# A change to a kernel

A Trainium2 kernel in raw Bass for eight cores. Each change is traced through the code before it is run; then its result is given, and at the end why.

## The inputs

From the reference program:

~~~python
D_MODEL = 2048
BATCH = 8
SEQ = 2048
DEPTH = 4
CHUNK = 64
QBLK = 128
EPS = 1e-6
A_HEADS = 8
A_NOPE = 128
A_ROPE = 64
A_VDIM = 128
A_QLORA = 512
A_KVLORA = 256
ROPE_THETA = 10000.0
B_HEADS = 8
B_HDIM = 128
B_PREV = 8
B_BAND = (B_PREV + 1) * CHUNK
REL_CLIP = 128
SG_WIDTH = D_MODEL
SG_GROUPS = 8
SG_LEN = 128
A_WIDTH = A_HEADS * A_VDIM
B_WIDTH = B_HEADS * B_HDIM
AB_WIDTH = A_WIDTH + B_WIDTH
AB_IN = A_QLORA + A_KVLORA + A_ROPE + 3 * B_WIDTH + AB_WIDTH
N_EVEN = (DEPTH + 1) // 2
N_ODD = DEPTH // 2
kernel_name = "hybrid_mla_bandattn_gmlp_sandwich_adaln"
def setup_inputs(seed: int = 0) -> dict:
    key = jax.random.key(seed)
    ks = jax.random.split(key, 20)
    f32 = jnp.float32
    nrm = lambda k, shp, s: jax.random.normal(k, shp, f32) * s
    return {
        "x": nrm(ks[0], (BATCH, SEQ, D_MODEL), 1.0),
        "c": nrm(ks[1], (BATCH, D_MODEL), 1.0),
        "w_mod": nrm(ks[2], (DEPTH, D_MODEL, 3 * D_MODEL), 0.5 * D_MODEL ** -0.5),
        "b_mod": nrm(ks[3], (DEPTH, 3 * D_MODEL), 0.01),
        "g_pre": 1.0 + nrm(ks[4], (DEPTH, D_MODEL), 0.05),
        "g_post": 1.0 + nrm(ks[5], (DEPTH, D_MODEL), 0.05),
        "ab_w_in": nrm(ks[6], (N_EVEN, D_MODEL, AB_IN), D_MODEL ** -0.5),
        "a_g_q": 1.0 + nrm(ks[7], (N_EVEN, A_QLORA), 0.05),
        "a_w_uq": nrm(ks[8], (N_EVEN, A_QLORA, A_HEADS * (A_NOPE + A_ROPE)), A_QLORA ** -0.5),
        "a_g_kv": 1.0 + nrm(ks[9], (N_EVEN, A_KVLORA), 0.05),
        "a_w_ukv": nrm(ks[10], (N_EVEN, A_KVLORA, A_HEADS * (A_NOPE + A_VDIM)), A_KVLORA ** -0.5),
        "b_rel_bias": nrm(ks[11], (N_EVEN, B_HEADS, 2 * REL_CLIP + 1), 0.5),
        "ab_w_out": nrm(ks[12], (N_EVEN, AB_WIDTH, D_MODEL), AB_WIDTH ** -0.5),
        "sg_w_in": nrm(ks[13], (N_ODD, D_MODEL, 3 * SG_WIDTH), D_MODEL ** -0.5),
        "sg_ln_g": 1.0 + nrm(ks[14], (N_ODD, SG_WIDTH), 0.05),
        "sg_ln_b": nrm(ks[15], (N_ODD, SG_WIDTH), 0.01),
        "sg_w_s": nrm(ks[16], (N_ODD, SG_GROUPS, SG_LEN, SG_LEN), 0.5 * SG_LEN ** -0.5),
        "sg_b_s": 1.0 + nrm(ks[17], (N_ODD, SG_GROUPS, SG_LEN), 0.05),
        "sg_w_out": nrm(ks[18], (N_ODD, SG_WIDTH, D_MODEL), SG_WIDTH ** -0.5),
    }
~~~

## The kernel

This version passes the check below. Parts that the changes do not touch are left out, as marked.

~~~python
import numpy as np
from contextlib import ExitStack
import concourse.bass as bass
import concourse.mybir as mybir
from concourse.bass_utils import run_bass_kernel_spmd
F32 = mybir.dt.float32
BF16 = mybir.dt.bfloat16
AF = mybir.ActivationFunctionType
ALU = mybir.AluOpType
AX = mybir.AxisListType
S = 2048
D = 2048
# ... lines 13 to 15 left out
class Sema:
# ... lines 17 to 22 left out
    def up(self, key, by=1):
        self.n += by
        self.values[key] = self.n
        return by
    def also(self, key):
        self.values[key] = self.n
    def at(self, key):
        return self.values.get(key, 0) if self.first else self.values[key]
# ... lines 31 to 34 left out
    def wait_ge(self, sema, key, less=0):
        v = sema.at(key) - less
        if v > self.seen.get(sema.name, 0):
            self.seen[sema.name] = v
            self.e.wait_ge(sema.h, v)
class Banks:
# ... lines 41 to 44 left out
        self.sema = sema
        self.held = {}
    def put(self, b, key):
        old = self.held.get(b)
        self.held[b] = key
        self.of[key] = b
        if old is None or self.first:
            return self.sema["mm"], "start"
        return self.sema[self.out[old]], ("out", old)
    def at(self, key):
        return self.of.get(key, 0) if self.first else self.of[key]
    def taken(self, key, sema):
        self.out[key] = sema.name
        sema.also(("out", key))
class Slabs:
    def __init__(self):
        self.held = {}
    def put(self, buf, key):
        old = self.held.get(buf)
        self.held[buf] = key
        return "start" if old is None else ("done", old)
# ... lines 66 to 82 left out
SLAB = slab_plan()
MODS = {-1: [(0, 1), (0, 0)], 0: [(0, 2), (1, 1), (1, 0)], 1: [(1, 2), (2, 1), (2, 0)], 2: [(2, 2), (3, 1), (3, 0)], 3: [(3, 2)]}
MOD_STEPS = 18
IN_SLABS = (("bq0", "bq", 0, 832), ("bq1", "bq", 4, 1344), ("bk0", "bk", 0, 1856), ("bk1", "bk", 4, 2368),
# ... lines 87 to 93 stand in the diff
    j, k = divmod(s - 1, 11)
    return range(MOD_STEPS * j + 2 * k, MOD_STEPS * j + 2 * k + 2) if 0 <= j < len(MODS[stage]) and k < 9 else range(0)
MOD_FROM = 2
MOD_EVERY = 19
def odd_step(stage, k):
    j, s = divmod(k - MOD_FROM, MOD_EVERY)
    return MOD_STEPS * j + s if k >= MOD_FROM and j < len(MODS[stage]) and s < 16 else None
# ... lines 101 to 114 left out
def attn_items():
    items = []
    for p in range(8):
        for g in range(4):
            tiles = []
            if p < 4:
                for kt in range(4 * g + 4):
                    c0 = 0 if kt < 4 * g else (kt - 4 * g) * 128
                    tiles.append((p, g, kt, c0, 512 - c0, 8 if kt >= 4 * g else -1))
            else:
                for u in range(8):
                    if 4 * g - 4 + u >= 0:
                        c0 = 0 if u < 4 else 128 * (u - 4)
# ... lines 128 to 131 left out
ITEMS = attn_items()
PAIR_AT = [[it[0] for it in ITEMS].index(p) for p in range(8)]
LA = 3
TURN = 3
def score_banks():
    at = []
    side = 1
    for p, g, kt, c0, N, u, last, final in ITEMS:
# ... lines 140 to 167 left out
def program(tables):
    nc = bass.Bass("TRN2", target_bir_lowering=False)
    def din(name, shape, dt=F32):
        return nc.dram_tensor(name, list(shape), dt, kind="ExternalInput").ap()
    def dscr(name, shape, dt):
        return nc.dram_tensor(name, list(shape), dt).ap()
# ... lines 174 to 182 left out
    a_w_uq = din("a_w_uq", [2, 512, 1536])
# ... lines 184 to 187 left out
    crep = din("crep", [128, 16])
    ab_w_out = din("ab_w_out", [2, D, D])
    sg_w_in = din("sg_w_in", [2, D, 6144])
    lng_col = din("lng_col", [128, 32])
    lnb_col = din("lnb_col", [128, 32])
    sg_w_s = din("sg_w_s", [2, 8, 128, 128])
# ... lines 194 to 200 stand in the diff
    XB = dscr("XB", [S, D], F32)
# ... lines 202 to 208 stand in the diff
    BK = dscr("BK", [8, 128, S], BF16)
# ... lines 210 to 216 stand in the diff
            return es.enter_context(nc.sbuf_tensor(name, list(shape), dt))
        A = sb("A", [128, 16 * 2048], BF16)
        A3 = A[:].rearrange("p (k t) -> p k t", t=2048)
        AR = sb("AR", [128, 142 * 512], BF16)
        WB = [AR[:, 8192 * i:8192 * (i + 1)] for i in range(4)]
        V2 = AR[:, 32768:40960]
# ... lines 223 to 243 left out
        def H(i):
            return SL[i // 2][:, (i % 2) * 2048:(i % 2) * 2048 + 2048]
        def H32(i):
            return H(i).bitcast(F32)
        def Fs(j):
            return SL[j].bitcast(F32)
        def bank(b):
            return PS[:, b * 512:(b + 1) * 512]
        def mc(kind):
            return mcol[:, 16 * kind:16 * kind + 16]
        mrows = AR[0:32, 72400:72656].bitcast(F32)
        ident32 = AR[0:32, 72336:72400].bitcast(F32)
        def wview(key, nkc, ncols):
# ... lines 257 to 263 stand in the diff
            return AR[:, 69632 + 256 * (t % 2):69632 + 256 * (t % 2) + 256].bitcast(F32)
        rot = AR[:, 70144:70400].bitcast(F32)
        def vst(s):
            return AR[:, 65536 + 516 * s:65536 + 516 * s + 516].rearrange("p (h c) -> p h c", c=129)
# ... lines 268 to 275 left out
        def pair(p, what, n=4096):
# ... lines 277 to 280 left out
        def hqr(p):
            return pair(p, "qr").rearrange("p (h t) -> p h t", t=2048)
# ... lines 283 to 317 left out
        def sema(name):
            semas[name] = Sema(es, nc, name, tables)
            return semas[name]
        mm = sema("mm")
        mm.values["start"] = 0
        act_done = sema("act_done")
        dve_done = sema("dve_done")
        pool_done = sema("pool_done")
        ld_const = sema("ld_const")
        ld_ident = sema("ld_ident")
        ld_col = sema("ld_col")
        ld_w = [sema("ld_w%d" % i) for i in range(4)]
        ld_mod = [sema("ld_mod%d" % i) for i in range(7)]
        ld_blk = [sema("ld_blk%d" % i) for i in range(3)]
        ld_cst = [sema("ld_cst%d" % i) for i in range(2)]
        st_v = [sema("st_v%d" % i) for i in range(7)]
        ld_v = {2: sema("ld_v2"), 3: sema("ld_v3")}
        st_row = sema("st_row")
# ... lines 336 to 342 stand in the diff
        ld_bs = sema("ld_bs")
        st_ug = [sema("st_ug%d" % i) for i in range(3)]
        ld_ug = [sema("ld_ug%d" % i) for i in range(2)]
        banks = Banks(tables, semas)
        def w_sema(key):
            return ld_w[SLAB[key]]
        def block_in(stage, i):
            return ld_blk[i % 3] if stage % 2 == 1 and stage > 0 else ld_mod[i % mring(stage)]
        def eslot(key):
            name, l, i = key
            return i % 7 if name in ("va", "bv") else FM_AT.get((name, i), i % 4)
        def xbuf(n, t):
            return Fs(6) if n < 0 and t % 3 == 2 else Fs(3 + t % 3)
        def yrow(t):
            return Fs((1, 2, 6)[t % 3])
        def hring(n):
            return 4 if n < 0 else 3
# ... lines 360 to 366 stand in the diff
            def b6():
                turn["b6"] += 1
                return (turn["b6"] - 1) % 6
# ... lines 370 to 375 left out
            def nfm():
                turn["fm"] += 1
                return 4 * ((turn["fm"] - 1) % 2)
            def transposes(n, t):
                pe.wait_ge(dve_done, ("h", n, t))
                for q in range(2):
                    pe.wait_ge(*banks.put(6 + q, ("tr", n, t, q)))
                    tp = bank(6 + q).bitcast(BF16)
                    for j in range(8):
                        fc = 8 * q + j
                        ins = e.transpose(tp[:, j * 128:(j + 1) * 128], hrow(n, t)[:, fc * 128:(fc + 1) * 128], identb[:])
                    ins.then_inc(mm.h, mm.up(("tr", n, t, q)))
# ... lines 388 to 390 left out
            def out_stage(l):
                for u, (t, cg) in enumerate(OUT_UNITS):
# ... lines 393 to 402 left out
                    for kc in range(16):
                        ins = e.matmul(bank(b), A3[:, kc, t * 128:(t + 1) * 128], wv[:, kc, :], start=kc == 0, stop=kc == 15)
# ... lines 405 to 416 left out
            def fm_block(key, nkc, lhs, rhs):
                b0 = nfm()
                for tg in range(4):
                    pe.wait_ge(*banks.put(b0 + tg, key + (tg,)))
                for kc in range(nkc):
                    for tg in range(4):
                        ins = e.matmul(bank(b0 + tg), lhs(kc), rhs(kc, tg), start=kc == 0, stop=kc == nkc - 1)
                        if kc == nkc - 1:
                            ins.then_inc(mm.h, mm.up(key + (tg,)))
            def tokens_A(kc, tg):
                return A3[:, kc, tg * 512:(tg + 1) * 512]
            def start_sum(j):
# ... lines 429 to 431 left out
                for c in range(16):
                    ins = e.matmul(bank(j)[:, c:c + 1], macc(-1)[:, c * 128:(c + 1) * 128], onesf[:, 0:1], start=True, stop=True)
# ... lines 434 to 444 left out
            def lowrank_units(l, units):
                for t, name in units:
# ... lines 447 to 457 left out
                    for kc in range(16):
                        ins = e.matmul(bank(b)[:, 0:n], A3[:, kc, t * 128:(t + 1) * 128], wv[:, kc, :], start=kc == 0, stop=kc == 15)
# ... lines 460 to 463 left out
            def lowrank_turn(l, t):
# ... lines 465 to 468 left out
                pe.wait_ge(*banks.put(b, key))
                tp = bank(b).bitcast(BF16)
                for j in range(7):
                    ins = e.transpose(tp[:, j * 128:(j + 1) * 128], tq(t)[:, j * 128:(j + 1) * 128], identb[:])
                ins.then_inc(mm.h, mm.up(key))
# ... lines 474 to 490 left out
            def even_projection(l):
                lowrank(l)
                w = ("ukv", l)
                wkv = wview(w, 2, 2048)
                wkv4 = wkv.rearrange("p k (h c) -> p k h c", c=256)
# ... lines 496 to 502 stand in the diff
                                 lambda kc, tg: cn[:, 4 + kc, tg * 512:(tg + 1) * 512])
                    elif name == "va":
                        b0 = nfm()
                        for i in range(4 * h, 4 * h + 4):
                            t, half = i // 2, i % 2
                            b = b0 + i % 4
                            key = ("va", l, i)
                            pe.wait_ge(*banks.put(b, key))
                            for kc in range(2):
                                ins = e.matmul(bank(b), cn[:, 4 + kc, t * 128:(t + 1) * 128], wkv4[:, kc, 4 * half:4 * half + 4, 128:256],
                                               start=kc == 0, stop=kc == 1)
# ... lines 514 to 525 stand in the diff
                    w = (name, l)
                    wv = wview(w, 16, 512)
                    pe.wait_ge(w_sema(w), w)
                    if even_final(l, s) is not None:
                        mod_sum(l, even_final(l, s))
                    if fam in ("bq", "bk"):
                        cb = s % 4
                        fm_block((fam, l, blk0 + cb), 16, lambda kc: wv[:, kc, cb * 128:(cb + 1) * 128], tokens_A)
                    else:
                        for t in range(4 * (s % 4), 4 * (s % 4) + 4):
                            b = nb()
                            key = (fam, l, 16 * blk0 + t)
                            pe.wait_ge(*banks.put(b, key))
                            for kc in range(16):
                                ins = e.matmul(bank(b), A3[:, kc, t * 128:(t + 1) * 128], wv[:, kc, :], start=kc == 0, stop=kc == 15)
                            ins.then_inc(mm.h, mm.up(key))
                    if s % 4 == 3:
                        mm.also(("done", w))
            def attention(l):
                opened = {}
                for step in range(STEPS):
                    if step < len(ITEMS):
                        p, g, kt, c0, N, u, last, final = ITEMS[step]
                        q0 = g * 512 + c0
                        for k in range(SCORE_AT[step][1]):
                            pe.wait_ge(*banks.put(SCORE_AT[step][0] + k, ("s", l, step, k)))
                        ld = ld_pair[p % 2]
                        pe.wait_ge(ld["q"], (l, p))
                        pe.wait_ge(ld["k"], (l, p))
                        for h in range(2):
                            ins = e.matmul(sbank(step)[:, h, 0:N], hk(p)[:, h, kt * 128:(kt + 1) * 128], hq(p)[:, h, q0:q0 + N],
# ... lines 557 to 562 stand in the diff
                        ins.then_inc(mm.h, mm.up(("s", l, step)))
                    if LA <= step < len(ITEMS) + LA:
                        it = step - LA
                        p, g, kt, c0, N, u, last, final = ITEMS[it]
                        if u == 8 or 0 <= u < 4:
                            pe.wait_ge(pool_done, ("mask", l, it))
                        else:
                            pe.wait_ge(act_done, ("p", l, it))
                        pe.wait_ge(ld_pair[p % 2]["v"], (l, p))
                        for qt in range(c0 // 128, (c0 + N) // 128):
                            for h in range(2):
# ... lines 574 to 576 left out
                                if fresh:
                                    pe.wait_ge(*banks.put(ob, ("ob", l, p, g, ob)))
                                    opened[ob] = (p, g)
                                c = qt * 128 - c0
                                ins = e.matmul(regions(ob)[:, r % 3, :], pt(it)[:, h, c:c + 128], hv(p)[:, kt, h, :],
                                               start=fresh, stop=kt == 4 * g + qt, skip_group_check=True)
                        ins.then_inc(mm.h, mm.up(("pv", l, it)))
# ... lines 584 to 587 left out
                    if turned_at(step) is not None:
                        p, g = turned_at(step)
                        pe.wait_ge(pool_done, ("yg", l, p, g, 2))
                        pe.wait_ge(*banks.put(3, ("ytr", l, p, g)))
                        tp = bank(3).bitcast(BF16)
                        for h in range(2):
                            for qt in range(4):
                                ins = e.transpose(tp[:, (4 * h + qt) * 128:(4 * h + qt + 1) * 128], ytok(g)[:, qt, h, :], identb[:])
                        ins.then_inc(mm.h, mm.up(("ytr", l, p, g)))
            def odd_projection(l):
                tick = 0
                k = 0
                for fc in range(16):
                    cg, cb = fc // 4, fc % 4
                    for kind, tg in fc_units(fc):
# ... lines 603 to 610 left out
                        for kc in range(16):
                            ins = e.matmul(bank(b), wv[:, kc, cb * 128:(cb + 1) * 128], A3[:, kc, tg * 512:(tg + 1) * 512],
# ... lines 613 to 626 left out
            def spatial_turn(l):
                pe.wait_ge(dve_done, ("wsmask", l))
                for half in range(2):
# ... lines 630 to 632 left out
                    for j in range(4):
                        ins = e.matmul(bank(b)[:, j * 128:(j + 1) * 128], wsb[:, half * 4 + j, :], identb[:], start=True, stop=True)
# ... lines 635 to 881 left out
        def dve_program(e):
# ... lines 883 to 944 left out
            def take_fm(key):
                s = eslot(key)
                for tg in range(4):
                    if on_dve(key, tg):
                        k = key + (tg,)
                        dve.wait_ge(mm, k)
                        dve.wait_ge(st_e[s], key, less=16)
# ... lines 952 to 954 left out
            def mod_step(stage, i):
# ... lines 956 to 960 left out
                if k < 16:
                    if k == 0:
                        dve.wait_ge(act_done, "csF")
                        if j > 0 and stage < 0:
                            dve.wait_ge(mm, ("mcol", 0))
                        elif j > 0:
                            dve.wait_ge(st_row, MODS[stage][j - 1])
# ... lines 968 to 973 stand in the diff
                        e.scalar_tensor_tensor(acc, src, csF[:, k:k + 1], acc, ALU.mult, ALU.add
                                               ).then_inc(dve_done.h, dve_done.up(("mk", stage, j, k)))
            def start_scale():
                dve.wait_ge(mm, ("mcol", 0))
                e.tensor_tensor(mc(1), bank(0)[:, 0:16], first_t[:, 0:16], ALU.add).then_inc(dve_done.h, dve_done.up("scale"))
                banks.taken(("mcol", 0), dve_done)
# ... lines 980 to 982 left out
            def start_shift():
                dve.wait_ge(mm, ("mcol", 1))
                e.tensor_tensor(mc(0), bank(1)[:, 0:16], first_t[:, 16:32], ALU.add).then_inc(dve_done.h, dve_done.up("col0"))
                banks.taken(("mcol", 1), dve_done)
            def mod_finish(stage, j):
# ... lines 988 to 991 left out
                for c in range(4):
                    key = ("mod", l, kind, c)
                    dve.wait_ge(mm, ("mod", l, kind, 3))
                    e.tensor_tensor(acc[:, c * 512:(c + 1) * 512], bank(banks.at(key))[0:1, :], mblock(stage, i)[0:1, c * 512:(c + 1) * 512],
                                    ALU.add).then_inc(dve_done.h, dve_done.up(("mk", stage, j, 16)))
# ... lines 997 to 1005 left out
                else:
                    e.tensor_tensor(acc, acc, mblock(stage, i + 1)[0:1, :], ALU.mult).then_inc(dve_done.h, dve_done.up(("mk", stage, j, 17)))
                dve_done.also(("row", l, kind))
            def lowrank(l, t):
# ... lines 1010 to 1016 left out
                e.tensor_tensor(rot, kv[:, 256:384], cst(t), ALU.mult).then_inc(dve_done.h, dve_done.up(("erot", l, t)))
                dve.wait_ge(dve_done, ("erec", l, t))
                e.tensor_scalar(tq(t)[:, 512:768], kv[:, 0:256], est[:, c + 5:c + 6], None, ALU.mult
# ... lines 1020 to 1027 stand in the diff
                key = ("etr", l, t)
                tp = bank(banks.at(key)).bitcast(BF16)
                dve.wait_ge(mm, key)
                if l > 0:
                    dve.wait_ge(dve_done, ("h", l - 1, 15))
                for k0, n, g_t, g0 in ((0, 4, gq_t, i * 4), (4, 2, gkv_t, i * 2)):
                    e.tensor_tensor(cn[:, k0:k0 + n, t * 128:(t + 1) * 128],
                                    tp[:, k0 * 128:(k0 + n) * 128].rearrange("p (k t) -> p k t", t=128),
                                    g_t[:, g0:g0 + n].unsqueeze(2).broadcast_to([128, n, 128]), ALU.mult
# ... lines 1037 to 1052 stand in the diff
                    dve.wait_ge(mm, key)
                    dve.wait_ge(st_v[s], key, less=16)
                    e.tensor_copy(vst(s)[:, :, 0:128], bank(banks.at(key)).rearrange("p (h c) -> p h c", c=128)
                                  ).then_inc(dve_done.h, dve_done.up(("e", key)))
                    banks.taken(key, dve_done)
            def turned_key(l):
                wv1 = wview(("kv", l), 16, 384)
                dve.wait_ge(w_sema(("kv", l)), ("kv", l))
# ... lines 1061 to 1063 left out
            def even_projection(l):
# ... lines 1065 to 1084 left out
                lowrank_take(l, 15)
                ones = AR[:, 65536:65536 + 3612].rearrange("p (h c) -> p h c", c=129)[:, :, 128:129]
                dve.wait_ge(mm, ("tr", l - 1, 14, 1))
# ... lines 1088 to 1098 stand in the diff
                    elif name == "va":
# ... lines 1100 to 1106 stand in the diff
                        mod_finish(l, even_final(l, s))
                    if fam in ("bq", "bk"):
                        take_fm((fam, l, blk0 + s % 4))
                    elif fam == "bv":
                        for t in range(4 * (s % 4), 4 * (s % 4) + 4):
                            take_values(("bv", l, 16 * blk0 + t))
                    for i in even_slot(l, s):
                        mod_step(l, i)
            def attention(l):
                for step in range(STEPS):
# ... lines 1117 to 1123 left out
                    if step < len(ITEMS):
                        p, g, kt, c0, N, u, last, final = ITEMS[step]
                        if 3 <= u < 8:
                            nb_, b0 = (min(256, N), 0) if u >= 4 else (128, 256)
                            dve.wait_ge(mm, ("s", l, step))
                            dve.wait_ge(dve_done, ("bt", l, p))
                            e.tensor_tensor(sbank(step)[:, :, 0:nb_], sbank(step)[:, :, 0:nb_], bt(p)[:, :, b0:b0 + nb_], ALU.add
                                            ).then_inc(dve_done.h, dve_done.up(("bias", l, step)))
# ... lines 1132 to 1273 left out
        def pool_program(e):
            pool = Engine(e)
            slabs = Slabs()
            def slab(key):
                kind, l = key[0], key[1]
                i = l // 2
                b = SLAB[key]
                pool.wait_ge(mm, slabs.put(b, key))
                def load(src, nkc, ncols, width=None):
                    view = WB[b][:, 0:nkc * (width or ncols)].rearrange("p (k c) -> p k c", c=width or ncols)
                    e.dma_start(out=view[:, :, 0:ncols], in_=src.rearrange("(k p) c -> p k c", p=128)
                                ).then_inc(ld_w[b].h, ld_w[b].up(key, 16))
                if kind == "q":
                    load(ab_w_in[i][:, 0:512], 16, 512)
                elif kind == "kv":
                    load(ab_w_in[i][:, 512:832], 16, 320, 384)
# ... lines 1290 to 1298 stand in the diff
                    load((ab_w_out if l % 2 == 0 else sg_w_out)[i][:, cg * 512:(cg + 1) * 512], 16, 512)
                elif kind in ("u", "g", "v"):
                    c0 = {"u": 0, "v": 2048, "g": 4096}[kind] + key[2] * 512
                    load(sg_w_in[i][:, c0:c0 + 512], 16, 512)
                else:
                    c0 = [col for name, fam, blk0, col in IN_SLABS if name == kind][0]
                    load(ab_w_in[i][:, c0:c0 + 512], 16, 512)
# ... lines 1306 to 1316 left out
            def mod_block(stage, i):
# ... lines 1318 to 1327 left out
                elif k == 16:
                    e.dma_start(out=mblock(stage, i)[0:1, :], in_=b_mod[l:l + 1, kind * 2048:(kind + 1) * 2048]
                                ).then_inc(sem_.h, sem_.up((stage, i), 16))
                else:
# ... lines 1332 to 1342 stand in the diff
                slab((IN_SLABS[3][0], l))
                for s in range(-1, 40):
                    for i in even_slot(l, s + 1):
                        if i >= 3:
# ... lines 1347 to 1356 stand in the diff
                            pool.wait_ge(pool_done, prev)
                            prev = None
                        if u == 8:
                            pool.wait_ge(act_done, ("p", l, step))
                            e.memset(pt(step)[64:128, :, 0:64], 0.0).then_inc(pool_done.h, pool_done.up(("mask", l, step)))
                            mask = ("mask", l, step)
                        elif 0 <= u < 4:
                            pool.wait_ge(act_done, ("p", l, step))
                            e.memset(pt(step)[0:64, :, N - 64:N], 0.0).then_inc(pool_done.h, pool_done.up(("mask", l, step)))
                            mask = ("mask", l, step)
                        if p == 7 and g == 0 and last:
                            pool.wait_ge(mm, ("pair", l, 5))
                            slab(("out", l, 1))
                            slab(("out", l, 2))
                    if step >= LA and closes(ITEMS[step - LA]) is not None:
                        p, g = ITEMS[step - LA][0:2]
                        ob = closes(ITEMS[step - LA])
                        r0, r1 = 3 * ob, min(3 * ob + 3, 8)
                        prev = ("yg", l, p, g, ob)
                        pool.wait_ge(pool_done, mask)
                        if p == 0 and g == 0:
                            pool.wait_ge(st_e[1], ("gt", l, 61))
                            pool.wait_ge(st_e[2], ("gt", l, 62))
# ... lines 1380 to 1433 left out
        def sp_program(e):
# ... lines 1435 to 1465 left out
            def load_x(n, t):
                if n >= 1:
                    sp.wait_ge(st_x[t % 3], (n - 1, t))
# ... lines 1469 to 1471 left out
            def load_cst(l, t):
                if t >= 2:
                    sp.wait_ge(dve_done, ("erot", l, t - 2))
                e.dma_start(out=cst(t), in_=ropect[t * 128:(t + 1) * 128, :]).then_inc(ld_cst[t % 2].h, ld_cst[t % 2].up((l, t), 16))
# ... lines 1476 to 1485 stand in the diff
                sp.wait_ge(done, ("e", key))
                c = AR[:, 65536 + 516 * s:65536 + 516 * s + 516]
                e.dma_start(out=dst[t * 128:(t + 1) * 128, half * 516:(half + 1) * 516], in_=c).then_inc(st_v[s].h, st_v[s].up(key, 16))
            def even_projection(l):
                if l > 0:
                    for t in range(16):
                        load_cst(l, t)
                    sp.wait_ge(st_x[1], (l - 1, 13))
                    sp.wait_ge(act_done, ("x2", l - 1, 13))
# ... lines 1495 to 1505 stand in the diff
                    name, fam, blk0, c0 = IN_SLABS[s // 4]
                    if even_final(l, s) is not None:
                        mod_row(*MODS[l][even_final(l, s)])
                    if fam in ("bq", "bk"):
                        store_fm((fam, l, blk0 + s % 4))
                    for t in range(4 * (s % 4), 4 * (s % 4) + 4):
                        if fam == "bv":
                            store_values(("bv", l, 16 * blk0 + t), BV, t, blk0)
                        elif fam == "gt":
# ... lines 1515 to 1517 left out
                            e.dma_start(out=GT[t * 128:(t + 1) * 128, blk0 * 512:(blk0 + 1) * 512], in_=H(12 + k)[:, 0:512]
                                        ).then_inc(st_e[k].h, st_e[k].up(key, 16))
# ... lines 1520 to 1522 left out
            def stored(key):
                sem_ = st_v if key[0] in ("va", "bv") else st_e
                sp.wait_ge(sem_[eslot(key)], key)
            def pair_loads(l, p):
                ld = ld_pair[p % 2]
                h = 2 * p if p < 4 else 2 * p - 8
                names = ("qn", "kn", "va") if p < 4 else ("bq", "bk", "bv")
                src_q, src_k, src_v = (QN, KN, VA) if p < 4 else (BQ, BK, BV)
                if p >= 2:
                    sp.wait_ge(mm, ("pair", l, p - 2))
                    sp.wait_ge(pool_done, ("yg", l, p - 2, 3, 2))
# ... lines 1534 to 1540 stand in the diff
                    sp.wait_ge(mm, ("done", ("gt3", l)))
                if p >= 4:
                    e.dma_start(out=bt(p)[:, :, 0:256], in_=tb4[l // 2, h:h + 2].rearrange("h p c -> p h c")
                                ).then_inc(ld["b"].h, ld["b"].up((l, p), 16))
                    e.dma_start(out=bt(p)[:, :, 256:384], in_=tb3[l // 2, h:h + 2].rearrange("h p c -> p h c")
                                ).then_inc(ld["b"].h, ld["b"].up((l, p), 16))
                for i in range(2):
                    stored((names[0], l, h + i))
                    stored((names[1], l, h + i))
                e.dma_start(out=hq(p), in_=src_q[h:h + 2].rearrange("h p t -> p h t")).then_inc(ld["q"].h, ld["q"].up((l, p), 16))
                e.dma_start(out=hk(p), in_=src_k[h:h + 2].rearrange("h p t -> p h t")).then_inc(ld["k"].h, ld["k"].up((l, p), 16))
                for i in range(25, 32):
                    stored((names[2], l, i))
# ... lines 1554 to 1567 stand in the diff
                            ).then_inc(ld["g"].h, ld["g"].up((l, p), 16))
            def attention(l):
                for p in range(2, 8):
                    pair_loads(l, p)
            def out_stage(l):
                if l + 1 < DEPTH:
                    columns(l + 1)
                if l % 2 == 0:
                    sp.wait_ge(mm, ("pair", l, 6))
                    sp.wait_ge(pool_done, ("yg", l, 6, 3, 2))
# ... lines 1578 to 1582 left out
                else:
# ... lines 1584 to 1587 left out
                    sp.wait_ge(pool_done, ("sp", l, 15, 3))
# ... lines 1589 to 1679 left out
def _host_inputs(inputs, b):
# ... lines 1681 to 1684 left out
        return np.ascontiguousarray(np.asarray(v, dtype=f).reshape(-1, 128).T)
    def cols(m):
        return np.ascontiguousarray(np.concatenate([col(m[l]) for l in range(m.shape[0])], axis=1))
# ... lines 1688 to 1695 left out
    tb3 = np.empty((2, 8, 128, 128), dtype=f)
    tb3[:, :, 0:64, :] = TB[:, :, :, 128:256]
    tb3[:, :, 64:128, :] = TB[:, :, :, 64:192]
    crep = np.ascontiguousarray(np.broadcast_to(tab[:, :, 256].reshape(1, 16), (128, 16)), dtype=f)
    half = 32
# ... lines 1701 to 1706 stand in the diff
        "x": x, "ccol": col(c), "first_col": first,
        "w_mod": inputs["w_mod"], "b_mod": inputs["b_mod"],
        "g_pre": inputs["g_pre"], "g_post": inputs["g_post"],
        "ab_w_in": inputs["ab_w_in"], "gq_col": cols(np.asarray(inputs["a_g_q"])), "a_w_uq": inputs["a_w_uq"],
        "gkv_col": cols(np.asarray(inputs["a_g_kv"])), "a_w_ukv": inputs["a_w_ukv"],
# ... lines 1712 to 1718 stand in the diff
def kernel(**inputs):
    inputs = {k: np.asarray(v) for k, v in inputs.items()}
    if DEPTH not in _NC:
# ... lines 1722 to 1735 left out
~~~

## The check

Each version is built for the chip and then run in the instruction-level simulator with its race detector on. The run must end, and the outputs must be finite and agree with the reference within bounds. A version can fail by a data race, a semaphore race, a deadlock, NaN or inf, wrong values, a read of memory that it has not written, or a refusal by the build. The simulator fills memory that was never written with NaN and refuses most reads of bytes that still belong to an earlier tile.

## Change 1, to the kernel above

~~~diff
--- before.py
+++ after.py
@@ -87,7 +87,9 @@
             ("bv0", "bv", 0, 2880), ("bv1", "bv", 1, 3392),
             ("gt0", "gt", 0, 3904), ("gt1", "gt", 1, 4416), ("gt2", "gt", 2, 4928), ("gt3", "gt", 3, 5440))
 HEAD_ORDER = [(name, h) for h in range(8) for name in ("kn", "va", "qn", "qr")]
-FM_AT = {it: k % 4 for k, it in enumerate([it for it in HEAD_ORDER if it[0] != "va"])}
+FM_AT = {it: k % 4 for k, it in enumerate([it for it in HEAD_ORDER if it[0] in ("kn", "qn")])}
+def rotary_units(h):
+    return ((2 * h + i, (2 * h + i) // 4, (2 * h + i) % 4) for i in range(2))
 def mod_steps(stage):
     return 16 if stage < 0 else MOD_STEPS
 def even_slot(stage, s):
@@ -194,7 +196,7 @@
     sg_b_s = din("sg_b_s", [2, 1024])
     sg_w_out = din("sg_w_out", [2, D, D])
     ident_d = din("ident", [128, 128])
-    ropecs = din("ropecs", [128, S])
+    ropecs = din("ropecs", [4, 128, 1024])
     ropect = din("ropect", [S, 128])
     out = nc.dram_tensor("out", [S, D], F32, kind="ExternalOutput").ap()
     XA = dscr("XA", [S, D], F32)
@@ -202,7 +204,7 @@
     X = {-1: x_in, 0: XB, 1: XA, 2: XB, 3: out}
     MROW = dscr("MROW", [12, D], F32)
     QN = dscr("QN", [8, 128, S], BF16)
-    QR = dscr("QR", [8, 128, S], BF16)
+    QR = dscr("QR", [4, 128, S], BF16)
     KN = dscr("KN", [8, 128, S], BF16)
     VA = dscr("VA", [S, 8 * 129], BF16)
     BQ = dscr("BQ", [8, 128, S], BF16)
@@ -210,7 +212,7 @@
     BV = dscr("BV", [S, 8 * 129], BF16)
     GT = dscr("GT", [S, D], BF16)
     UG = dscr("UG", [16, 128, S], BF16)
-    FM_DST = {"kn": KN, "qn": QN, "qr": QR, "bq": BQ, "bk": BK}
+    FM_DST = {"kn": KN, "qn": QN, "bq": BQ, "bk": BK}
     es = ExitStack()
     with es:
         def sb(name, shape, dt):
@@ -257,7 +259,15 @@
             return WB[SLAB[key]][:, 0:nkc * ncols].rearrange("p (k c) -> p k c", c=ncols)
         cn = AR[:, 32768:32768 + 6 * 2048].rearrange("p (k t) -> p k t", t=2048)
         KR = AR[:, 53280:55328]
-        CS = Fs(4)
+        def cs(tg):
+            return AR[:, 49152 + 2048 * (tg % 2):51200 + 2048 * (tg % 2)].bitcast(F32).rearrange("p (k t) -> p k t", t=512)
+        def turned(n):
+            return AR[:, 45056 + 2048 * (n % 2):47104 + 2048 * (n % 2)].bitcast(F32).rearrange("p (k t) -> p k t", t=512)
+        def qslot(n):
+            return AR[:, 55328 + 512 * (n % 3):55840 + 512 * (n % 3)]
+        def uq_views(l):
+            w = WB[SLAB[("uq", l)]]
+            return w[:, 0:6144], w[:, 6144:8192]
         def tq(t):
             return AR[:, 55328 + 896 * (t % 2):55328 + 896 * (t % 2) + 896]
         def cst(t):
@@ -336,7 +346,8 @@
         ld_rep = sema("ld_rep")
         ld_x = [sema("ld_x%d" % i) for i in range(3)]
         st_x = [sema("st_x%d" % i) for i in range(3)]
-        ld_cs = sema("ld_cs")
+        ld_cs = [sema("ld_cs%d" % i) for i in range(2)]
+        st_q = [sema("st_q%d" % i) for i in range(3)]
         st_e = [sema("st_e%d" % i) for i in range(4)]
         ld_pair = [{n: sema("ld_%s%d" % (n, p)) for n in ("q", "qr", "k", "v", "g", "b")} for p in range(2)]
         ld_ws = sema("ld_ws")
@@ -360,7 +371,7 @@
         def hrow(n, t):
             return (HB[0], HB[1], H(14), H(15))[t % 4] if n < 0 else (HB[0], HB[1], H(15))[t % 3]
         def on_dve(key, part):
-            return part % 2 == 0
+            return part % 2 == 0 and key[0] != "va"
         def pe_program(e):
             pe = Engine(e)
             turn = {"b6": 0, "nb": 0, "fm": 0, "lr": 0}
@@ -496,7 +507,8 @@
                 pe.wait_ge(w_sema(w), w)
                 pe.wait_ge(dve_done, ("ecn", l, 15))
                 wuq = ("uq", l)
-                wq4 = WB[SLAB[wuq]].rearrange("p (k h c) -> p k h c", k=4, c=256)
+                wq4 = uq_views(l)[0].rearrange("p (k h c) -> p k h c", k=4, c=192)
+                wr4 = uq_views(l)[1].rearrange("p (k j c) -> p k j c", k=4, c=128)
                 for name, h in HEAD_ORDER:
                     if name == "kn":
                         fm_block(("kn", l, h), 2, lambda kc: wkv[:, kc, h * 256:h * 256 + 128],
@@ -514,12 +526,20 @@
                             ins.then_inc(mm.h, mm.up(key))
                         if h == 7:
                             mm.also(("done", w))
+                    elif name == "qn":
+                        pe.wait_ge(w_sema(wuq), wuq)
+                        fm_block((name, l, h), 4, lambda kc: wq4[:, kc, h, 0:128],
+                                 lambda kc, tg: cn[:, kc, tg * 512:(tg + 1) * 512])
                     else:
-                        c0 = 0 if name == "qn" else 128
-                        pe.wait_ge(w_sema(wuq), wuq)
                         pe.wait_ge(dve_done, ("uqrot", l))
-                        fm_block((name, l, h), 4, lambda kc: wq4[:, kc, h, c0:c0 + 128],
-                                 lambda kc, tg: cn[:, kc, tg * 512:(tg + 1) * 512])
+                        b0 = nfm()
+                        for n, tg, j in rotary_units(h):
+                            key = ("qr", l, n)
+                            b = b0 + n % 2
+                            pe.wait_ge(*banks.put(b, key))
+                            for kc in range(4):
+                                ins = e.matmul(bank(b), wr4[:, kc, j, :], cn[:, kc, tg * 512:(tg + 1) * 512], start=kc == 0, stop=kc == 3)
+                            ins.then_inc(mm.h, mm.up(key))
                 mm.also(("done", wuq))
                 for s in range(40):
                     name, fam, blk0, c0 = IN_SLABS[s // 4]
@@ -557,6 +577,7 @@
                                            start=True, stop=p >= 4)
                         if p < 4:
                             pe.wait_ge(ld["qr"], (l, p))
+                            pe.wait_ge(pool_done, ("qz", l, p))
                             for h in range(2):
                                 ins = e.matmul(sbank(step)[:, h, 0:N], KR[:, kt * 128:(kt + 1) * 128], hqr(p)[:, h, q0:q0 + N],
                                                start=False, stop=True)
@@ -968,6 +989,8 @@
                         elif stage > 0:
                             dve.wait_ge(st_x[0], (stage - 1, 15))
                             dve.wait_ge(act_done, ("x2", stage - 1, 15))
+                        if j == 0 and stage >= 0 and stage % 2 == 0:
+                            dve.wait_ge(pool_done, ("e", ("qr", stage, 15)))
                         e.tensor_scalar(acc, src, csF[:, 0:1], None, ALU.mult).then_inc(dve_done.h, dve_done.up(("mk", stage, j, 0)))
                     else:
                         dve.wait_ge(dve_done, ("mk", stage, j, k - 1))
@@ -1020,8 +1043,9 @@
                                 ).then_inc(dve_done.h, dve_done.up(("ekvn", l, t)))
                 banks.taken(("ekv", l, t), dve_done)
                 dve.wait_ge(dve_done, ("erot", l, t))
-                half = [rot[:, 64 * k:64 * k + 64].unsqueeze(1).broadcast_to([128, 2, 64]) for k in range(2)]
-                e.tensor_tensor(tq(t)[:, 768:896].rearrange("p (r c) -> p r c", c=64), half[0], half[1], ALU.add
+                half = [rot[:, 64 * k:64 * k + 64].rearrange("p (x c) -> p x c", c=32).unsqueeze(2).broadcast_to([128, 2, 2, 32])
+                        for k in range(2)]
+                e.tensor_tensor(tq(t)[:, 768:896].rearrange("p (x r c) -> p x r c", x=2, r=2), half[0], half[1], ALU.add
                                 ).then_inc(dve_done.h, dve_done.up(("tqk", l, t)))
             def lowrank_take(l, t):
                 i = l // 2
@@ -1037,16 +1061,22 @@
                                     ).then_inc(dve_done.h, dve_done.up(("ecn", l, t)))
                 e.tensor_copy(KR[:, t * 128:(t + 1) * 128], tp[:, 768:896]).then_inc(dve_done.h, dve_done.up(("kr", l, t)))
                 banks.taken(key, dve_done)
-            def take_rotary(key):
-                s = eslot(key)
-                for tg in range(4):
-                    k = key + (tg,)
-                    dve.wait_ge(mm, k)
-                    dve.wait_ge(ld_cs, key[1])
-                    dve.wait_ge(st_e[s], key, less=16)
-                    e.tensor_tensor(H(12 + s)[:, tg * 512:(tg + 1) * 512], bank(banks.at(k)), CS[:, tg * 512:(tg + 1) * 512], ALU.mult
-                                    ).then_inc(dve_done.h, dve_done.up(("e", k)))
-                    banks.taken(k, dve_done)
+            def take_rotary(l, n, tg):
+                key = ("qr", l, n)
+                raw = bank(banks.at(key))
+                cos, sin = cs(tg)[:, 0, :], cs(tg)[:, 1, :]
+                t = turned(n)
+                dve.wait_ge(mm, key)
+                dve.wait_ge(ld_cs[tg % 2], (l, tg))
+                if n >= 2:
+                    dve.wait_ge(pool_done, ("e", ("qr", l, n - 2)))
+                elif l > 0:
+                    dve.wait_ge(st_x[0], (l - 1, 15))
+                    dve.wait_ge(act_done, ("x2", l - 1, 15))
+                e.tensor_tensor(t[:, 0, :], raw, cos, ALU.mult).then_inc(dve_done.h, dve_done.up(("qt", l, n)))
+                e.tensor_tensor(t[0:64, 1, :], raw[64:128, :], sin[64:128, :], ALU.mult).then_inc(dve_done.h, dve_done.up(("qt", l, n)))
+                e.tensor_tensor(t[64:128, 1, :], raw[0:64, :], sin[0:64, :], ALU.mult).then_inc(dve_done.h, dve_done.up(("qt", l, n)))
+                banks.taken(key, dve_done)
             def take_values(key):
                 if on_dve(key, key[2]):
                     s = eslot(key)
@@ -1088,11 +1118,12 @@
                 dve.wait_ge(mm, ("tr", l - 1, 15, 1))
                 e.memset(ones, 1.0).then_inc(dve_done.h, dve_done.up(("vones", l)))
                 dve.wait_ge(dve_done, ("vones", l))
-                wq4 = WB[SLAB[("uq", l)]].rearrange("p (k h c) -> p k h c", k=4, c=256)
+                wq = uq_views(l)[0].rearrange("p (kj hh c) -> p kj hh c", hh=2, c=192)
+                wr = uq_views(l)[1].rearrange("p (kj x hh c) -> p kj x hh c", x=2, hh=2, c=32)
                 dve.wait_ge(w_sema(("uq", l)), ("uq", l))
-                e.tensor_scalar(wq4[:, :, :, 192:224], wq4[:, :, :, 160:192], -1.0, None, ALU.mult
-                                ).then_inc(dve_done.h, dve_done.up(("uqrot", l)))
-                e.tensor_copy(wq4[:, :, :, 224:256], wq4[:, :, :, 128:160]).then_inc(dve_done.h, dve_done.up(("uqrot", l)))
+                for x in range(2):
+                    e.tensor_copy(wr[:, :, x, :, :], wq[:, :, :, 128 + 32 * x:160 + 32 * x]
+                                  ).then_inc(dve_done.h, dve_done.up(("uqrot", l)))
                 for name, h in HEAD_ORDER:
                     if name == "kn":
                         take_fm(("kn", l, h))
@@ -1100,7 +1131,8 @@
                         for i in range(4 * h, 4 * h + 4):
                             take_values(("va", l, i))
                     elif name == "qr":
-                        take_rotary(("qr", l, h))
+                        for n, tg, j in rotary_units(h):
+                            take_rotary(l, n, tg)
                 for s in range(40):
                     name, fam, blk0, c0 = IN_SLABS[s // 4]
                     if even_final(l, s) is not None:
@@ -1290,9 +1322,9 @@
                 elif kind == "ukv":
                     load(a_w_ukv[i], 2, 2048)
                 elif kind == "uq":
-                    wq4 = WB[b].rearrange("p (k h c) -> p k h c", k=4, c=256)
+                    wq4 = uq_views(l)[0].rearrange("p (k h c) -> p k h c", k=4, c=192)
                     for kc in range(4):
-                        e.dma_start(out=wq4[:, kc, :, 0:192], in_=a_w_uq[i, kc * 128:(kc + 1) * 128, :].rearrange("p (h c) -> p h c", c=192)
+                        e.dma_start(out=wq4[:, kc, :, :], in_=a_w_uq[i, kc * 128:(kc + 1) * 128, :].rearrange("p (h c) -> p h c", c=192)
                                     ).then_inc(ld_w[b].h, ld_w[b].up(key, 16))
                 elif kind == "out":
                     cg = key[2]
@@ -1332,11 +1364,22 @@
                     e.dma_start(out=mblock(stage, i)[0:1, :], in_=(g_post if kind == 2 else g_pre)[l:l + 1, :]
                                 ).then_inc(sem_.h, sem_.up((stage, i), 16))
             def even_projection(l):
-                pool.wait_ge(mm, ("va", l, 7))
-                slab((IN_SLABS[0][0], l))
-                pool.wait_ge(mm, ("va", l, 19))
-                slab((IN_SLABS[1][0], l))
-                slab((IN_SLABS[2][0], l))
+                for h in range(8):
+                    if h == 1:
+                        pool.wait_ge(mm, ("va", l, 7))
+                        slab((IN_SLABS[0][0], l))
+                    if h == 4:
+                        pool.wait_ge(mm, ("va", l, 19))
+                        slab((IN_SLABS[1][0], l))
+                        slab((IN_SLABS[2][0], l))
+                    for n, tg, j in rotary_units(h):
+                        pool.wait_ge(dve_done, ("qt", l, n))
+                        if n >= 3:
+                            pool.wait_ge(st_q[n % 3], (l, n - 3))
+                        else:
+                            pool.wait_ge(mm, ("etr", l, 15))
+                        e.tensor_tensor(qslot(n), turned(n)[:, 0, :], turned(n)[:, 1, :], ALU.add
+                                        ).then_inc(pool_done.h, pool_done.up(("e", ("qr", l, n))))
                 pool.wait_ge(mm, ("done", ("uq", l)))
                 for i in range(3):
                     mod_block(l, i)
@@ -1347,10 +1390,27 @@
                             mod_block(l, i)
                     if s % 4 == 2 and s // 4 + 4 < 10:
                         slab((IN_SLABS[s // 4 + 4][0], l))
+                pool.wait_ge(st_row, MODS[l][-1])
+                clear_rotary(l, 0)
+            def clear_rotary(l, p):
+                for x in range(2):
+                    for hh in range(2):
+                        r0 = 64 * x + 32 * (1 - hh)
+                        e.memset(hqr(p)[r0:r0 + 32, hh, :], 0.0).then_inc(pool_done.h, pool_done.up(("qz", l, p)))
             def attention(l):
                 slab(("out", l, 0))
                 prev = None
                 for step in range(len(ITEMS) + LA):
+                    for p in range(1, 4):
+                        if step == PAIR_AT[p - 1] + 28:
+                            if p == 1:
+                                for k in range(4):
+                                    pool.wait_ge(st_e[k], ("gt", l, 60 + k))
+                                for i in range(25, 32):
+                                    pool.wait_ge(st_v[eslot(("bv", l, i))], ("bv", l, i))
+                            else:
+                                pool.wait_ge(mm, ("pair", l, p - 2))
+                            clear_rotary(l, p)
                     if step < len(ITEMS):
                         p, g, kt, c0, N, u, last, final = ITEMS[step]
                         if (u == 8 or 0 <= u < 4) and prev is not None:
@@ -1476,10 +1536,17 @@
             def store_fm(key):
                 s = eslot(key)
                 if key[0] != "qn":
-                    sp.wait_ge(dve_done, ("e", key + (3 if key[0] == "qr" else 2,)))
-                if key[0] != "qr":
-                    sp.wait_ge(act_done, ("e", key + (3,)))
+                    sp.wait_ge(dve_done, ("e", key + (2,)))
+                sp.wait_ge(act_done, ("e", key + (3,)))
                 e.dma_start(out=FM_DST[key[0]][key[2]], in_=H(12 + s)).then_inc(st_e[s].h, st_e[s].up(key, 16))
+            def load_cs(l, tg):
+                if tg >= 2:
+                    sp.wait_ge(dve_done, ("qt", l, 4 * tg - 5))
+                e.dma_start(out=cs(tg).rearrange("p k t -> p (k t)"), in_=ropecs[tg]
+                            ).then_inc(ld_cs[tg % 2].h, ld_cs[tg % 2].up((l, tg), 16))
+            def store_rotary(l, n, tg, j):
+                sp.wait_ge(pool_done, ("e", ("qr", l, n)))
+                e.dma_start(out=QR[j, :, tg * 512:(tg + 1) * 512], in_=qslot(n)).then_inc(st_q[n % 3].h, st_q[n % 3].up((l, n), 16))
             def store_values(key, dst, t, half):
                 s = eslot(key)
                 done = dve_done if on_dve(key, key[2]) else act_done
@@ -1495,11 +1562,17 @@
                     sp.wait_ge(dve_done, ("h", l - 1, 13))
                 else:
                     sp.wait_ge(dve_done, ("h", -1, 13))
-                e.dma_start(out=CS, in_=ropecs[:, :]).then_inc(ld_cs.h, ld_cs.up(l, 16))
+                load_cs(l, 0)
+                load_cs(l, 1)
                 for name, h in HEAD_ORDER:
                     if name == "va":
                         for i in range(4 * h, 4 * h + 4):
                             store_values(("va", l, i), VA, i // 2, i % 2)
+                    elif name == "qr":
+                        for n, tg, j in rotary_units(h):
+                            store_rotary(l, n, tg, j)
+                            if n in (3, 7):
+                                load_cs(l, tg + 2)
                     else:
                         store_fm((name, l, h))
                 for s in range(40):
@@ -1534,7 +1607,9 @@
                 elif p == 0:
                     sp.wait_ge(st_row, MODS[l][-1])
                     sp.wait_ge(mm, ("done", ("uq", l)))
-                    sp.wait_ge(dve_done, ("e", ("qr", l, 7, 3)))
+                    sp.wait_ge(pool_done, ("e", ("qr", l, 15)))
+                    for n in (13, 14, 15):
+                        sp.wait_ge(st_q[n % 3], (l, n))
                 else:
                     sp.wait_ge(mm, ("done", ("gt2", l)))
                 if p == 7:
@@ -1554,14 +1629,15 @@
                 e.dma_start(out=hv(p).rearrange("p t h c -> p t (h c)"), in_=src_v[:, h * 129:h * 129 + 258].rearrange("(t p) c -> p t c", p=128)
                             ).then_inc(ld["v"].h, ld["v"].up((l, p), 16))
                 if p < 4:
-                    for i in range(2):
-                        stored(("qr", l, h + i))
                     if p == 1:
                         for i in range(60, 64):
                             stored(("gt", l, i))
                         for i in range(25, 32):
                             stored(("bv", l, i))
-                    e.dma_start(out=hqr(p), in_=QR[h:h + 2].rearrange("h p t -> p h t")).then_inc(ld["qr"].h, ld["qr"].up((l, p), 16))
+                    for x in range(2):
+                        for hh in range(2):
+                            r0 = 64 * x + 32 * hh
+                            e.dma_start(out=hqr(p)[r0:r0 + 32, hh, :], in_=QR[p, r0:r0 + 32, :]).then_inc(ld["qr"].h, ld["qr"].up((l, p), 16))
                 for i in range(4):
                     stored(("gt", l, 16 * (p // 2) + 12 + i))
                 e.dma_start(out=hg(p).rearrange("p t h c -> p t (h c)"), in_=GT[:, p * 256:(p + 1) * 256].rearrange("(t p) c -> p t c", p=128)
@@ -1701,6 +1777,8 @@
     freqs = (10000.0 ** (-np.arange(half, dtype=f) / f(half))).astype(f)
     ang = (np.arange(S, dtype=f)[None, :] * freqs[:, None]).astype(f)
     cs = np.concatenate([np.cos(ang), np.cos(ang), np.sin(ang), np.sin(ang)], 0).astype(f)
+    rows = (np.concatenate([np.cos(ang)] * 4, 0), np.concatenate([np.sin(ang), np.sin(ang), -np.sin(ang), -np.sin(ang)], 0))
+    cs4 = np.stack([np.concatenate([r[:, 512 * k:512 * k + 512] for r in rows], 1) for k in range(4)], 0).astype(f)
     b0 = np.asarray(inputs["b_mod"], dtype=f)[0]
     first = np.concatenate([col(b0[2048:4096]), col(b0[0:2048]), col(np.asarray(inputs["g_pre"], dtype=f)[0])], axis=1)
     d = {
@@ -1712,7 +1790,7 @@
         "tb4": tb4, "tb3": tb3, "crep": crep, "ab_w_out": inputs["ab_w_out"],
         "sg_w_in": inputs["sg_w_in"], "lng_col": cols(np.asarray(inputs["sg_ln_g"])), "lnb_col": cols(np.asarray(inputs["sg_ln_b"])),
         "sg_w_s": inputs["sg_w_s"], "sg_b_s": np.asarray(inputs["sg_b_s"], dtype=f).reshape(2, 1024), "sg_w_out": inputs["sg_w_out"],
-        "ident": np.eye(128, dtype=f), "ropecs": cs, "ropect": cs.T,
+        "ident": np.eye(128, dtype=f), "ropecs": cs4, "ropect": cs.T,
     }
     return {k: np.ascontiguousarray(np.asarray(v, dtype=f)) for k, v in d.items()}
 _NC = {}
~~~

### Trace

1. The diff, in order.
- `FM_AT` now numbers only `kn` and `qn`, so the `H(12+s)` / `st_e` slots shift. `rotary_units` gives 16 rotary units n.
- `ropecs` becomes [4,128,1024], `QR` becomes [4,128,S], and `FM_DST` loses `qr`.
- New AR views are `cs`, `turned`, `qslot` and `uq_views`.
- `ld_cs` becomes two semaphores, and `st_q` adds three.
- `on_dve` is false for `va`.
- PE gets new `qn`/`qr` branches (banks `b0 + n % 2`) and a `qz` wait in scores.
- DVE gets a `mod_step` wait, a new `tqk` layout, a new `take_rotary` and a new `uqrot`.
- Pool's uq load is packed. Rotary adds are interleaved with slab loads, and `clear_rotary` is added.
- SP gets `load_cs`, `store_rotary` and new pair loads. The host builds `cs4`.

2. Slots. `kn` h takes slot 2h mod 4 and `qn` h takes 2h+1 mod 4. Sixteen items give slots 0,1,2,3,0,... The wait `st_e[s], key, less=16` follows the store order in SP, which uses the same `HEAD_ORDER`. Consistent.

3. AR ranges in bf16 columns. `cn` is 32768–45056, `turned` 45056–49152, `cs` 49152–53248, `KR` 53280–55328 and `qslot` 55328–56864. They are disjoint from each other. `qslot` overlaps `tq` (55328–57120). Pool waits `mm, ("etr", l, 15)` for n < 3, and that transpose is the last reader of `tq`. What earlier phases keep at 45056–53248 is in lines left out. The printed waits are those on `st_x`, `x2` and `h`, and they cannot be matched to an owner.

4. Rotation arithmetic. `wr` views each 128-column group as (x, hh, c), so row 64x+32hh+c holds half x of head 2j+hh.
- `wq` with `(kj hh c)` gives 16 groups of two heads, and both sides are [128,16,2,32].
- `t[0:64,1]` takes `raw[64:128]` times `-sin`, and `t[64:128,1]` takes `raw[0:64]` times `+sin`.
- The sum is x1·cos − x2·sin and x2·cos + x1·sin.
- `tqk` lays the key out as (x, r, c), with each half repeated for two heads. `hqr` is zero in the other head's rows, so the contraction is right.

5. Operand legality. Each `take_rotary` instruction has one PSUM and one SBUF input, so the Trainium skill's limit of one PSUM tensor input on VectorE is kept. Pool's add reads and writes SBUF only (`turned`, `qslot`), which satisfies the rule that GpSimd has no PSUM access. Legal.

6. `uqrot`. DVE waits for `ld_w` of uq, then writes 6144:8192 of that slab. The load itself followed the old slab's `done`, so the old readers are finished. PE waits `("uqrot", l)` before its first `qr` matmul. Closed.

7. PE banks. Each head calls `nfm()` four times in the order kn, va, qn, qr. So kn and qn share one half of the banks, and va and qr share the other. If kn starts at 0, `va` of head h uses banks 4–7, and `qr` of head h uses 4 and 5 (n = 2h and 2h+1). `va` of head h+1 then reuses 4–7, so its `banks.put` waits until `qr` of head h has been taken by DVE (`banks.taken(key, dve_done)` in `take_rotary`). The opposite starting parity gives the same relation.

8. DVE trips.
- n = 0 and 1 wait for `mm` and `ld_cs`.
- From n = 2 there is `dve.wait_ge(pool_done, ("e", ("qr", l, n - 2)))`. So n = 8 needs Pool's add 6, n = 9 needs add 7 and n = 10 needs add 8.

9. Pool trips.
- At h = 0 it does adds 0 and 1.
- At h = 1 it waits `va` 7, loads `bq0`, then does adds 2 and 3. At h = 2 and 3 it does adds 4 to 7.
- At h = 4, before adds 8 and 9, it waits `("va", l, 19)` (the end of head 4's va), then runs `slab(bq1)` and `slab(bk0)`.

Can Pool get past these? Each `slab` begins with `pool.wait_ge(mm, slabs.put(b, key))`, a wait on `("done", old)` of the buffer's occupant, and it stands in Pool's own stream ahead of adds 8 and 9.

10. Which occupant does `bk0` replace? `slab_plan` is left out, but the buffers can be counted. `WB` has four, and every slab's loaded view begins at column 0 of its buffer, so no two live slabs share one. At h = 4 four slabs are live:
- `ukv`, read by kn and va through head 7;
- `uq`, read by qn and qr through head 7;
- `bq0` and `bq1`, just loaded and not used before `for s in range(40)`.

So `bk0` must take a buffer occupied by one of these four. The earliest of their `done` keys is `ukv`, set by `if h == 7: mm.also(("done", w))` after the va of head 7. `uq`, `bq0` and `bq1` finish later still. Whatever the plan assigns, Pool waits at least for PE to finish va of head 7.

11. Does PE get there while Pool waits?
- Adds 0 to 7 are done. DVE takes n = 8 and 9, evicts its part of kn head 5, and reaches n = 10, where it waits for add 8. Add 8 stands after `slab(bk0)` on Pool, so DVE stops there.
- PE runs `qr` of head 5 (n = 10 and 11 into banks 4 and 5), then kn of head 6 in the other half. At va of head 6, i = 24 goes to bank `b0 + 0`, held by `("qr", l, 10)`. That bank is released only after DVE takes n = 10, so PE stops.
- va of head 7 is never issued, and `("done", ("ukv", l))` is never reached.

The cycle: Pool waits for PE (done ukv), PE waits for DVE (bank of qr 10), and DVE waits for Pool (add 8).

12. Could another engine break it? The bank of qr 10 is taken only by `take_rotary` on DVE, and add 8 exists only in Pool's loop. ACT and SP increment neither. In the old code Pool had no rotary work, so sitting at `slab(bk0)` until ukv was done held nobody up. That is the difference which matters.

13. Remaining places.
- `load_cs(l, 2)` and `load_cs(l, 3)` follow stores n = 3 and n = 7 and wait qt 3 and qt 7 (4·tg−5). These are reached before the stall and are consistent.
- Pool's `clear_rotary(l, 0)` and SP's four quadrant loads of `hqr` cover complementary rows. For p = 1 to 3 the clears wait for the pair two back, or for the gt and bv stores. No fault shows, but layer 0 does not get that far.

14. Weighing. The stall at head 5–6 of layer 0 follows from in-order streams and the count of four weight buffers, on every schedule. The unseen owners of AR 45056–53248 could yield an earlier race, but no printed line shows one. The forecast is a deadlock with Pool at `slab(bk0)`, DVE at rotary unit 10 and PE at va of head 6.

Verdict before the run: it deadlocks (chance of passing: 4 in 100).

### Result

The version deadlocked.

~~~text
DeadlockException: Deadlock detected!
simulate(): machine quiescent with 5 timeline(s) still parked — deadlock:
  Core 0: DVE waits for PL, PL waits for PE, PE waits for DVE.
  Core 0: DVE is stuck at I-32362 (EventSemaphore, just before kernel.py:1076): pool_done (Sem103) is 8 and must be >= 9. PL I-38358 (TensorTensor, kernel.py:1381) would add 1, but comes 4 instructions after I-38354, where PL is stuck; 599 more instructions would add to it.
  Core 0: PL is stuck at I-38354 (EventSemaphore, just before kernel.py:1316): mm (Sem100) is 170 and must be >= 188. PE I-1352 (Matmult, kernel.py:524) would add 1, but comes 2 instructions after I-1350, where PE is stuck; 2574 more instructions would add to it.
  Core 0: PE is stuck at I-1350 (EventSemaphore, just before kernel.py:524): dve_done (Sem102) is 356 and must be >= 359. DVE I-32363 (TensorTensor, kernel.py:1076) would add 1, but comes 1 instruction after I-32362, where DVE is stuck; 2964 more instructions would add to it.
  Core 0: ACT is stuck at I-27625 (EventSemaphore, just before kernel.py:839): mm (Sem100) is 170 and must be >= 171. PE I-1352 (Matmult, kernel.py:524) would add 1, but comes 2 instructions after I-1350, where PE is stuck; 2574 more instructions would add to it.
  Core 0: SP is stuck at I-40409 (EventSemaphore, just before kernel.py:1549): pool_done (Sem103) is 8 and must be >= 9. PL I-38358 (TensorTensor, kernel.py:1381) would add 1, but comes 4 instructions after I-38354, where PL is stuck; 599 more instructions would add to it.
~~~

## Trying a fix

Steps 9 to 11 found it: PL, with `pool_done` 8, needs `mm` 188, va 31 of `ukv`, at `slab(bk0)`; PE, at 170, waits for the bank of qr 10; DVE waits for add 8. The `bk0` load must follow the rotary adds, not precede them.

~~~diff
--- before.py
+++ after.py
@@ -1372,5 +1372,4 @@
                         pool.wait_ge(mm, ("va", l, 19))
                         slab((IN_SLABS[1][0], l))
-                        slab((IN_SLABS[2][0], l))
                     for n, tg, j in rotary_units(h):
                         pool.wait_ge(dve_done, ("qt", l, n))
@@ -1381,4 +1380,5 @@
                         e.tensor_tensor(qslot(n), turned(n)[:, 0, :], turned(n)[:, 1, :], ALU.add
                                         ).then_inc(pool_done.h, pool_done.up(("e", ("qr", l, n))))
+                slab((IN_SLABS[2][0], l))
                 pool.wait_ge(mm, ("done", ("uq", l)))
                 for i in range(3):
~~~

The remaining waits inside the loop, va 7 and va 19, need only adds already issued, so DVE and PE can finish all heads before Pool waits for `ukv`. The order of the slab loads is unchanged. The risk is a fault that the stall hid: the new `clear_rotary` writes in attention, or the owners of the new AR views, which rest partly on left-out lines. Those clears appear ordered by their waits, so passing is likelier than not. Chance of passing: 76 in 100.

The patched version failed with a data race.

~~~text
RaceCondition: Serialization hazard (Pool instruction with Q7 core 2 writing SBUF partitions 32-47 then Pool instruction with Q7 core 0 writing SBUF partitions 32-47): the earlier instruction is Pool instruction #150 and engine Pool is only synchronized with Pool instructions through #147 when the current instruction issues; two Q7 cores both reading, or both writing, the same 16 SBUF partitions at the same time can corrupt data and hang the Pool engine (seen on trn2 hardware). Make the Pool engine wait for the earlier instruction's completion before it issues the current one.
Earlier instruction:
I-38556 :  PL TensorTensor out=[dt.bfloat16@AR_set+60192:[[72704, 128], [1, 256]]] in=[dt.float32@AR_set+15872:[[36352, 128], [1, 256]], dt.bfloat16@AR_set+47872:[[72704, 128], [1, 256]]] op=AluOpType.mult  update:S[pool_done]++1
Current instruction:
[cut]
~~~

### A second try, on top of the first

The deadlock is gone; a fault that it hid now shows. The earlier instruction is a Pool multiply over 128 partitions from `AR`, so core 2 writes 32-47. The current one is cut; core 0 on 32-47 means a start at partition 32, which is the first memset of `clear_rotary` (`r0` = 32). At step 28 of pair 0, group 2, whose last item is 23, has closed at step 26; steps 24 to 27 carry no mask, so nothing has waited for `prev`. Change 1 added the clears without waits on Pool's own work. Masks at 0:64 or 64:128 have the same hazard, and so have masks and multiplies issued after a clear. Pool must wait for its latest work, `prev` or else `mask`, before the clear and for `qz` after it. The four memsets all use cores 0 and 1 on disjoint partitions.

~~~diff
--- before.py
+++ after.py
@@ -1398,4 +1398,5 @@
                         r0 = 64 * x + 32 * (1 - hh)
                         e.memset(hqr(p)[r0:r0 + 32, hh, :], 0.0).then_inc(pool_done.h, pool_done.up(("qz", l, p)))
+                pool.wait_ge(pool_done, ("qz", l, p))
             def attention(l):
                 slab(("out", l, 0))
@@ -1411,4 +1412,5 @@
                             else:
                                 pool.wait_ge(mm, ("pair", l, p - 2))
+                            pool.wait_ge(pool_done, mask if prev is None else prev)
                             clear_rotary(l, p)
                     if step < len(ITEMS):
~~~

Every masked item sets `prev` to None, so the chosen key is always Pool's newest compute work, and the closing wait orders all that follows. Both waits are on instructions already issued by Pool and cannot deadlock. The clear of pair 0 is ordered after add 15 through `st_row`. What remains is a further race, in the memory shared by pairs 1 to 3 or in layer 2, where left-out lines decide. Chance of passing: 80 in 100.

The patched version passed the check.

The run confirms that the deadlock and the reported race are gone; the patched version was not run on a chip. It cures both. The first try's "must follow the rotary adds" was stricter than the deadlock needs: the last bank of a rotary unit that va 31 waits behind is that of qr 13, and DVE takes it once add 11 is done, so the load need only follow adds 8 to 11. The patch also puts it after adds 12 to 15. The wait after each clear holds Pool, and no run tested it alone; for pair 0 the mask's wait chain already orders it. The first try's "Those clears appear ordered by their waits" was false. That `prev` names a group's last increment rests on left-out lines.

## Why change 1 failed

The rule for the deadlock comes from the code and the message: a wait in an engine's stream holds all its later work. Before the change Pool had no rotary work behind the `bk0` load, so its wait for `ukv` held nobody up. A chip would hang too: the Trainium skill's page on debugging hangs lists an unsatisfiable set of semaphore waits as a cause.

The rule for the race comes from the simulator's message and from the Trainium skill's GPSIMD page: consecutive Pool instructions are no barrier between the Q7 cores. The core that serves a partition is counted from the operand's start partition, so two instructions with different starts can put two cores on the same 16 partitions. Before the change no clears stood in Pool's stream. The masks, which also start at 0 or 64, were already fenced from the multiplies by the waits on `prev` and `mask`. The hazard is real on trn2.

The trace in hindsight. The forecast reached the real cause of the deadlock. Step 10 decided it: counting four live buffers showed that `bk0` must wait at least for `ukv`, although `slab_plan` was left out. Step 11 then named the three stuck points, and the message confirms each one. The bound in step 10 proved exact.

Step 3's doubt about earlier owners of the AR columns rests on left-out lines; no race was reported there, and the patched version passed. Step 13 found no fault in the clears, with the reservation that layer 0 does not get that far. It did not ask whether Pool's own earlier instructions are ordered against those memsets. The first repair run showed that they were not, so step 13's "No fault shows" missed a fault, and some wait before a clear in attention is needed. The waits after the clears were not tested alone.

To carry over. When compute is interleaved into an engine stream that also issues buffer loads, find for each load the last reader of the buffer it replaces. Then check that this reader can finish using only the compute placed before that load. On Pool, also compare the start partitions of new instructions with those of their neighbours, and wait where different cores meet on the same partitions and nothing orders them yet.
